# A change to a kernel

A Trainium2 kernel in raw Bass. Each change is traced through the code before it is run; then its result is given, and at the end why.

## The inputs

From the reference program:

~~~python
D_MODEL = 1024
BATCH = 1
SEQ = 1024
DEPTH = 2
GRID_W = 64
CTX_LEN = 256
BRANCH = 256
MIX_WIDTH = 4 * BRANCH
CONV_K = 3
ATT_HEADS = 4
ATT_KV_HEADS = 2
HEAD_DIM = 64
ROPE_THETA = 10000.0
Q_BLOCK = 128
HG_HEADS = 4
HG_DK = BRANCH // HG_HEADS
HG_DV = BRANCH // HG_HEADS
HG_CHUNK = 64
FN_GROUPS = 4
FN_DIM = BRANCH // FN_GROUPS
EPS = 1e-6
IN_SPLITS = (256, 256, 256, 256,
             256, 128, 128, 256,
             256, 256, 256, 256, 256,
             256, 256)
IN_COLS = 3584
DEPTH_2 = 1
N_ATTN_HEADS = 16
QK_NOPE_DIM = 64
QK_ROPE_DIM = 32
V_HEAD_DIM = 64
Q_LORA_RANK = 384
KV_LORA_RANK = 256
ATTN_SCALE = (QK_NOPE_DIM + QK_ROPE_DIM) ** -0.5
N_SSD_HEADS = 16
SSD_HEAD_DIM = 64
SSD_GROUPS = 2
HEADS_PER_GROUP = N_SSD_HEADS // SSD_GROUPS
SSD_STATE = 128
SSD_CONV = 5
SSD_CHUNK = 128
D_INNER = N_SSD_HEADS * SSD_HEAD_DIM
GN = SSD_GROUPS * SSD_STATE
XBC_WIDTH = D_INNER + 2 * GN
ATTN_WIDTH = N_ATTN_HEADS * V_HEAD_DIM
D_FF = 2816
FFN_CONV = 3
def setup_inputs(seed=0):
    out = dict(first_inputs(seed))
    for name, value in second_inputs(seed + 1).items():
        if name != "x":
            out[name + "_2"] = value
    return out
def setup_inputs(seed=0):
    import zlib
    import numpy as np
    out = dict(_drawn_inputs(seed))
    spreads = {}
    factors = {'ctx': 8.0,
     'c_ctx': 6.066,
     'q_norm_g': 8.0,
     'k_norm_g': 8.0,
     'hgrn_lb': 5.538,
     'hgrn_norm_g': 3.657,
     'ctx_2': 3.024,
     'q_norm_2': 8.0,
     'ssd_conv_b_2': 5.704,
     'ssd_d_2': 7.409,
     'ffn_conv_b_2': 8.0}
    for name, (base, spread) in spreads.items():
        noise = np.random.default_rng([zlib.crc32(name.encode()), seed]).standard_normal(out[name].shape)
        drawn = base * np.exp(spread * noise) if base else spread * noise
        out[name] = __import__('jax').numpy.asarray(drawn.astype(out[name].dtype))
    for name, factor in factors.items():
        out[name] = (out[name] * factor).astype(out[name].dtype)
    return out
~~~

## The kernel

This version passes the check below. Parts that the changes do not touch are left out, as marked.

~~~python
import numpy as np
import concourse.bass as bass
import concourse.mybir as mybir
from contextlib import ExitStack
from concourse.alu_op_type import AluOpType as ALU
ACT = mybir.ActivationFunctionType
AX = mybir.AxisListType
F32 = mybir.dt.float32
U32 = mybir.dt.uint32
F32R = mybir.dt.float32r
P = 128
D = 1024
KD = D // P
CTX, LAT = 256, 1024
T = CTX + LAT
NT, CT_, = T // P, CTX // P
BR = 256
EPS = 1e-6
HD = 64
HALF = 512
ALL_BLOCKS = [(0, CTX), (CTX, HALF), (CTX + HALF, HALF)]
LAT_BLOCKS = ALL_BLOCKS[1:]
# ... lines 23 to 37 left out
A_A = A_W + W_SLOTS * W_BYTES
A_B = A_A + NT * D * 4
A_R = A_B + NT * D * 4
A_C = A_R + 77 * 1024
# ... lines 42 to 49 left out
    def sems(self, *names):
        self.n += 1
        return [self.nc.alloc_semaphore(f"{n}_{self.n}") for n in names]
    def done(self, sems):
        self.nc.clear_and_free_semaphores(list(sems))
        self.nc.all_engine_barrier(sem_only=True)
class Layout:
    def __init__(self, k, offset, end):
        self.k, self.o, self.end = k, offset, end
    def __call__(self, name, shape, dt=F32):
        size = int(np.prod(shape[1:])) * 4
        size = (size + 31) // 32 * 32
        assert self.o + size <= self.end, (name, self.o + size - self.end)
        t = self.k.at(name, shape, self.o, dt)
        self.o += size
        return t
class WeightStream:
    def __init__(self, k, chunks, limit, then):
        self.k, self.chunks, self.limit, self.then = k, chunks, limit, then
        self.ring = [k.at(f"w{i}", [P, KD * HALF], A_W + i * W_BYTES) for i in range(W_SLOTS)]
        self.landed = [k.nc.alloc_semaphore(f"weights_landed{i}") for i in range(W_SLOTS)]
        self.products = k.nc.alloc_semaphore("products")
        self.count = 0
        self.end = {}
        self.loaded = 0
        self.taken = 0
    def take(self, n):
        first = self.taken
# ... lines 78 to 81 left out
        _, kt, cols = self.chunks[c]
# ... lines 83 to 98 left out
        src = self.chunks[c][0]
# ... lines 100 to 170 left out
        self.first, self.n_moves = KD, n_moves
# ... lines 172 to 191 left out
    def bank(self, m):
        return self.k.ps[:, 6 + m % 2, :]
# ... lines 194 to 224 left out
        def link(ins):
            ins.then_inc(self.chain, 1)
            n[0] += 1
            dve.wait_ge(self.chain, n[0])
# ... lines 229 to 283 left out
def project_split(k, jobs, *rooms, moves=(), beside=None, banks=8):
    nc, ws, ps = k.nc, k.ws, k.ps
    NX, NW = 2, 3
# ... lines 287 to 343 left out
    def landed(engine, n, upto=99):
# ... lines 345 to 406 left out
                dve.tensor_tensor(xl[i % NX][:, 0:s["tn"]], x_of(s), xh[i % NX][:, 0:s["tn"]].bitcast(F32),
                                  ALU.subtract).then_inc(x_low, 1)
# ... lines 409 to 443 left out
def modulate_normalize(k, tiles, xt, gain):
    nc, ws, ps, d = k.nc, k.ws, k.ps, k.d
    mods, nt = k.mods, len(tiles)
    lay, rows = Layout(k, A_R, A_C), Layout(k, A_B, A_R)
# ... lines 448 to 458 left out
    def bank(n, half):
        return 4 + 2 * (n % 2) + half
    with nc.Block() as block:
        @block.sync
        def _(sp):
            for i, name in enumerate(("c", "c_ctx", "c_2", "c_ctx_2")):
                src = d[name] if len(d[name].shape) == 1 else d[name][0]
# ... lines 466 to 472 left out
        def _(dve):
            def scale(n):
# ... lines 475 to 493 left out
            turned = ps[:, 2, 0:4 * KD].rearrange("p (j q s) -> p j q s", j=2, q=KD)
# ... lines 495 to 559 left out
    k.done(sems + x_in + mods.sems)
class Heads(Beside):
    NH, NQ, HALVES = 6, 4, ((0, 5), (5, 10))
    def __init__(self, k, layer, qkv, qt, kt, v, lay, first):
        self.k, self.layer, self.qkv, self.qt, self.kt, self.v, self.first = k, layer, qkv, qt, kt, v, first
        NH = self.NH
# ... lines 566 to 571 left out
        (self.tables_in, self.chain, self.squared, self.summed, self.mean_done, self.rooted, self.rotated, self.transposed,
         self.out, self.values) = self.sems = k.sems(
# ... lines 574 to 579 left out
    def load(self, sp):
        d, NH = self.k.d, self.NH
        for h in range(NH):
            g = d["q_norm_g"] if h < self.NQ else d["k_norm_g"]
            sp.dma_start(self.gains[:, h, :], g[self.layer:self.layer + 1, :].to_broadcast([P, HD])).then_inc(self.tables_in, 16)
        for t, n in ((self.cos, 0), (self.sin, 1)):
# ... lines 586 to 592 stand in the diff
        stat = self.stat
        for s in range(self.steps):
            for t in self.reduce_at.get(s + 1, ()):
# ... lines 596 to 598 left out
                if t >= 2:
                    act.wait_ge(self.summed, t - 1)
                act.activation(self.sq[t % 2][:, :, :], self.heads(t), ACT.Square).then_inc(self.squared, 1)
# ... lines 602 to 612 stand in the diff
                act.wait_ge(self.mean_done, half + 1)
                act.activation(stat[:, a:b, :], stat[:, a:b, :], ACT.Sqrt).then_inc(self.rooted, 1)
            if s - 2 in self.tile_at:
                t = self.tile_at[s - 2]
                act.wait_ge(self.transposed, t + 1)
                act.copy(self.qt[0:HD, :, t * P:(t + 1) * P],
                         self.k.ps[0:HD, 6, :].rearrange("p (h c) -> p h c", h=self.NQ))
                act.copy(self.kt[0:HD, :, t * P:(t + 1) * P],
                         self.k.ps[0:HD, 7, 0:2 * P].rearrange("p (h c) -> p h c", h=2)).then_inc(self.out, 1)
            yield
    def dve(self, dve, landed):
        n = [0]
        NH, stat = self.NH, self.stat
        def link(ins):
            ins.then_inc(self.chain, 1)
            n[0] += 1
            dve.wait_ge(self.chain, n[0])
# ... lines 630 to 633 left out
        def part(t, p):
# ... lines 635 to 648 left out
            if p == 2:
                link(dve.tensor_tensor(self.t2[:, :, :], x2, c, ALU.mult))
                link(dve.tensor_tensor(x1, o1, self.t1[:, :, :], ALU.subtract))
                dve.tensor_tensor(x2, o2, self.t2[:, :, :], ALU.add).then_inc(self.rotated, 1)
# ... lines 653 to 660 stand in the diff
                if t in (4, 9):
                    a, b = self.HALVES[t // 5]
                    dve.wait_ge(self.summed, t + 1)
                    dve.tensor_scalar(stat[:, a:b, :], stat[:, a:b, :], 1.0 / HD, EPS, ALU.mult, ALU.add
                                      ).then_inc(self.mean_done, 1)
            if s - 1 in self.root_at:
                half = self.root_at[s - 1]
                a, b = self.HALVES[half]
                dve.wait_ge(self.tables_in, 16 * (NH + 2))
# ... lines 670 to 697 left out
def recurrence(k, qk, a, v, o, sums, outputs, lay, mods=None):
    nc, ps, d = k.nc, k.ps, k.d
# ... lines 700 to 703 left out
    first = want.index(True)
# ... lines 705 to 714 left out
    with nc.Block() as block:
# ... lines 716 to 721 left out
        def _(pool):
            def subtract(r, u, g):
# ... lines 724 to 884 left out
        def _(pe):
# ... lines 886 to 918 left out
            def outputs_of(r, u):
# ... lines 920 to 926 left out
                for h in range(4):
                    c, out = h // 2, ps[:, 6 + h % 2, h // 2 * HD:(h // 2 + 1) * HD]
                    pe.matmul(out, r.sc[:, h % 2, c, :], v[:, t, h * HD:(h + 1) * HD], start=(c == 0), stop=False,
                              skip_group_check=True)
# ... lines 931 to 963 left out
def recurrence_norm(k, layer, o, stat, yt, t_from, lay, moves):
    nc, ps, d = k.nc, k.ps, k.d
    gain = lay("gain", [P, 2])
    moved, gain_in, mean_done, rooted, inverted, scaled, transposed, evacuated = sems = k.sems(
# ... lines 968 to 1010 left out
    k.done(sems)
def mixer_layer(k, layer, XT, YT):
# ... lines 1013 to 1019 left out
    def fm(cols, dst, do, toks, ct0=0):
        return dict(mode="fm", x=x, kt=KD, cols=cols, toks=toks, do=do,
                    dst=lambda s, n: dst(s + ct0)[:, toks[n][0]:toks[n][0] + toks[n][1]])
    def tm(cols, dst, do, toks):
        return dict(mode="tm", x=x, kt=KD, cols=cols, toks=toks, do=do, dst=dst)
# ... lines 1025 to 1031 stand in the diff
    rows = [k.at(f"qkv{i}", [P, NT // 2, HALF], yt + 4 * i * T * 4) for i in range(2)]
    def qkv(t, end=None):
        r = rows[t // 5]
        return r[:, t % 5, :] if end is None else r[:, t % 5:t % 5 + end - t, :]
    heads = Heads(k, layer, qkv, qt, kt, v, spare(), KD + 1)
    project_split(k, [tm(HALF, lambda s, n: qkv(n), "copy", all_tiles),
                      fm(BR, lambda c: YT[:, 2 + c, :], "silu", ALL_BLOCKS),
                      dict(fm(HALF, lambda s: gate[:, s % 2, :], "copy", ALL_BLOCKS), second="times_silu",
# ... lines 1040 to 1055 stand in the diff
    done_rows = d["branches"].rearrange("(c p) t -> p c t", p=P)
    project_split(k, [dict(fm(HALF, lambda s: fu[:, s, :] if s < 2 else YT[:, 4 + s, :], "copy", ALL_BLOCKS), silu_from=2)],
                  Layout(k, lay.o, A_C), moves=[(done_rows[:, 2:4, :], YT[:, 2:4, :])], beside=conv)
    lay = Layout(k, A_R + 2 * T * 4, A_C)
    fourier(k, fu, YT, ctx_out, lay, [(done_rows[:, 0:2, :], YT[:, 0:2, :])])
    lay = Layout(k, A_R, A_C)
    a = [lay(f"a{i}", [P, 2, T]) for i in range(2)]
# ... lines 1063 to 1071 left out
                      tm(BR, lambda s, n: v[:, n, :], "copy", all_tiles)],
                  Layout(k, A_B, A_B + 4 * T * 4), Layout(k, lay.o, A_C), beside=gates)
    lay = Layout(k, rest, A_C)
# ... lines 1075 to 1080 left out
def latents_prepare(k, raw, cqT, ckvT, krT, dt, lay, lay2, tables):
    nc, ps, d = k.nc, k.ps, k.d
# ... lines 1083 to 1088 left out
    (in_, squared, mean_done, rooted, chain, scaled, transposed, out_act, out_dve) = sems = k.sems(
# ... lines 1090 to 1123 left out
            def link(ins):
                ins.then_inc(chain, 1)
                n[0] += 1
                dve.wait_ge(chain, n[0])
# ... lines 1128 to 1188 left out
    nc, ps, d = k.nc, k.ps, k.d
# ... lines 1190 to 1194 left out
    ready, copied, swapped, turned, first_half, second_half = sems = k.sems(
        "products_ready", "plain_copied", "swapped", "turned", "first_half", "second_half")
# ... lines 1197 to 1250 left out
        self.sems = k.sems("pair_weights_in0", "pair_weights_in1", "pair_products", "pair_out", "rope_placed",
                           "rows_zeroed", "rows_set", "values_high", "values_low")
# ... lines 1253 to 1255 left out
        self.pv_done, self.q_high, self.q_low, self.k_high, self.k_low = pv_done, q_high, q_low, k_high, k_low
# ... lines 1257 to 1265 left out
        ps, ckvT, cqT = self.k.ps, self.ckvT, self.cqT
# ... lines 1267 to 1287 left out
        ps, Q, Kt, vh = self.k.ps, self.Q, self.Kt, self.V[p % 2][0]
# ... lines 1289 to 1317 left out
        t0 = 4 * (g - 5)
# ... lines 1319 to 1362 left out
        for high, low in V:
# ... lines 1364 to 1370 left out
        self.k, self.dt, self.w_end, self.tot, self.eac, self.acT, self.first = k, dt, w_end, tot, eac, acT, 1
# ... lines 1372 to 1374 left out
        self.ones = lay("ones", [P, P])
        self.ac_high = lay("ac_high", [P, LAT // P, 4, 8], F32R)
        self.split = lay("ac_parts", [P, LAT // P, 4, 4, 8])
# ... lines 1378 to 1382 left out
        for dst, src in ((self.bias, d["ssd_dt_bias_2"]), (self.alog, d["ssd_a_log_2"])):
# ... lines 1384 to 1392 left out
        def link(ins):
            ins.then_inc(self.chain, 1)
            n[0] += 1
            dve.wait_ge(self.chain, n[0])
# ... lines 1397 to 1427 left out
        for half in range(2):
# ... lines 1429 to 1448 left out
        ps = self.k.ps
# ... lines 1450 to 1469 left out
def ssd_scan(k, xs, bt, ct, btm, dt, acT, tri, w_end, tot, eac, y, skip, lay, lay2, room):
    nc, ps, d = k.nc, k.ps, k.d
    NLT = LAT // P
# ... lines 1473 to 1475 left out
    U = NT
    xw = [[room(f"xw{w}{i}", [P, D]) for i in range(2)] for w in range(2)]
    S = [[room(f"s{w}{i}", [P, D]) for i in range(2)] for w in range(2)]
# ... lines 1479 to 1486 left out
     placed, z_ready, exped, w_ready, diag_done, y_out) = sems = k.sems(
# ... lines 1488 to 1661 left out
            def add(t, g, what, done=off_added):
                yt = y[:, t, half(g)]
                if (t, g) in y_at:
                    dve.wait_ge(*y_at[t, g])
                else:
                    first = min(t, NLT - 1 - t)
                    dve.wait_ge(skipped, 4 * first + (2 if t >= NLT // 2 else 0) + g + 1)
                dve.tensor_tensor(yt, what, yt, ALU.add).then_inc(done, 1)
                count[done] += 1
                y_at[t, g] = (done, count[done])
# ... lines 1672 to 1749 left out
def ffn_up(k, XT, G, rooms):
    nc, ps, d, ws = k.nc, k.ps, k.d, k.ws
    NX, NW, NB = 3, 2, LAT // HALF
# ... lines 1753 to 1767 left out
        ws.end[c] = base + PER * (i + 1)
# ... lines 1769 to 1903 left out
    nc, ps, d, ws = k.nc, k.ps, k.d, k.ws
# ... lines 1905 to 1910 left out
    even, odd = lay("even", [P, 2, M]), lay("odd", [P, 2, M])
    both = [[lay(f"sum{i}", [P, 257]), lay(f"difference{i}", [P, 257])] for i in range(2)]
    (tab_in, moved, folded, channels, mid_ready, z_act, z_dve, chain, gated) = sems = k.sems(
        "tables_in", "moved", "folded", "channels", "middle_ready", "z_by_act", "z_by_dve", "dve_chain", "gated")
# ... lines 1915 to 1922 left out
        ws.end[chunk_ctx] = ws.count
# ... lines 1924 to 1928 left out
        ws.end[chunk_lat[b]] = ws.count
    lat = fu[:, :, CTX:T]
    def z_of(n):
        kind, t = items[n]
# ... lines 1933 to 2002 left out
            def link(ins):
                ins.then_inc(chain, 1)
                n[0] += 1
                dve.wait_ge(chain, n[0])
# ... lines 2007 to 2042 left out
    def begin(self, first, last, bank, lay, col=0):
        k, ws = self.k, self.k.ws
        self.first, self.last, self.bank, self.col = first, last, bank, slice(col, col + P)
# ... lines 2046 to 2055 left out
        d, row = self.k.d, i * HALF
        which = 0 if row < 3 * D else 1 if row < M2 else 2
        off = row - (0, 3 * D, M2)[which]
        src = (d["b_mod"][0:1, :], d["b_mod"][1:2, :], d["b_mod_2"][0:1, :])[which]
# ... lines 2060 to 2065 left out
        k, ws, c, j = self.k, self.k.ws, self.chunks[i], i - self.first
        bank = self.bank(j)
# ... lines 2068 to 2081 left out
        k, ws, c, j = self.k, self.k.ws, self.chunks[i], i - self.first
# ... lines 2083 to 2095 left out
class Rooms:
    def __init__(self, *rooms):
        self.rooms = rooms
    def __call__(self, name, shape, dt=F32):
        size = (int(np.prod(shape[1:])) * 4 + 31) // 32 * 32
        room = next(r for r in self.rooms if r.o + size <= r.end)
        return room(name, shape, dt)
# ... lines 2103 to 2106 left out
        self.k, self.y, self.turned, self.gain, self.attn = k, y, turned, gain, attn
# ... lines 2108 to 2116 left out
        self.sems = self.sems + self.z_in
# ... lines 2118 to 2212 left out
def project_normalize(k, y, kt, tiles, sizes, xt, mod_cols, gain, lay, gates, post=None, pre=None, stored=None, beside=None):
    nc, ps, d, ws = k.nc, k.ps, k.d, k.ws
# ... lines 2215 to 2242 left out
    S = len(steps)
# ... lines 2244 to 2258 left out
    sems = k.sems("rows_in", "cols_in", "squared", "rooted", "dve_chain", "scaled", "transposed", "evac_act", "evac_dve",
                  "gate_ready", "x_high", "x_low", "w_high", "w_low", "drained_act", "drained_dve", "gated", "squares_spent")
# ... lines 2261 to 2263 left out
    sems = sems + x_in
    if stored is None:
        stored = k.sems(*[f"sum_stored{i}" for i in range(NS)])
        sems = sems + stored
# ... lines 2268 to 2277 left out
        who, count = drained_of[n]
# ... lines 2279 to 2287 left out
        for kind, j in order:
# ... lines 2289 to 2302 left out
    before = [list(range(nf))] + groups
# ... lines 2304 to 2315 left out
            def link(ins):
                ins.then_inc(chain, 1)
                chained[0] += 1
                dve.wait_ge(chain, chained[0])
                return chained[0]
# ... lines 2321 to 2367 left out
            def add(n):
                w, x = tiles[n], xs[n % NS]
                dve.wait_ge(x_in[n % NS], 16 * (n // NS + 1))
                if w["res"]:
                    if post is not None:
                        dve.wait_ge(gated, n - nf + 1)
                    else:
                        wait_drained(dve, n)
                    step_ready[n, "sum"] = link(dve.tensor_tensor(x[:, :], tmp[(n - nf) % NB][:, :], x[:, :], ALU.add))
                    store_ready[n] = chained[0]
# ... lines 2378 to 2436 left out
                dve.tensor_tensor(xl[i % NX][:, 0:s["tn"]], y(s["kk"], s["t0"], s["tn"]),
                                  xh[i % NX][:, 0:s["tn"]].bitcast(F32), ALU.subtract).then_inc(x_low, 1)
# ... lines 2439 to 2608 left out
                sp.dma_start(xs[n % NS][:, :], tiles[n]["src"]).then_inc(x_in[n % NS], 16)
# ... lines 2610 to 2634 left out
        self.k, self.LB, self.a, self.key, self.first = k, layer > 0, a, key, first
        self.e = [lay(f"e{i}", [P, T]) for i in range(2)]
        self.ones = lay("ones", [P, 1])
        self.lbp = lay("lbp", [P, 2, 4])
        self.g = lay("g", [P, 8, 4])
        self.lb_in, self.dve_chain, self.bounds, self.magnitude, self.shifted, self.act_chain = self.sems = k.sems(
            "bounds_in", "gates_dve_chain", "bounds_ready", "magnitude", "shifted", "gates_act_chain")
# ... lines 2642 to 2651 left out
        def link(ins, sem=self.dve_chain):
            ins.then_inc(sem, 1)
            counts[sem] = counts.get(sem, 0) + 1
            dve.wait_ge(sem, counts[sem])
# ... lines 2656 to 2705 left out
        count = [0]
        def link(ins):
            ins.then_inc(self.act_chain, 1)
            count[0] += 1
            act.wait_ge(self.act_chain, count[0])
# ... lines 2711 to 2756 left out
        self.S = [lay(f"s{n}{i}", [P, 2, HD]) for i in range(2)]
# ... lines 2758 to 2760 left out
        self.bank, self.keys_bank = 2 * direction, 4 + direction
# ... lines 2762 to 2772 left out
        first = self.qk[:, self.direction, self.order[u], :, :]
# ... lines 2774 to 2777 left out
def latent_attention(k, units, lay, scale, pairs):
    nc, ps = k.nc, k.ps
    NPT, NPR, LAG = 2, 4, 3
    kh = [lay(f"k_high{i}", [P, T], F32R) for i in range(2)]
    kl = [lay(f"k_low{i}", [P, T], F32R) for i in range(2)]
    qh = [lay(f"q_high{i}", [P, HALF], F32R) for i in range(2)]
    ql = [lay(f"q_low{i}", [P, HALF], F32R) for i in range(2)]
    prh = [lay(f"probs_high{i}", [P, HALF], F32R) for i in range(NPR)]
    prl = [lay(f"probs_low{i}", [P, HALF], F32R) for i in range(NPR)]
    mx = [lay(f"mx{i}", [P, 4]) for i in range(2)]
    rec = lay("rec", [P, HALF])
    pt = [pairs.krT[:, i * HALF:(i + 1) * HALF] for i in range(NPT)]
# ... lines 2790 to 2793 left out
    U, KEYS = len(units), T // P
    NQ = HALF // P
# ... lines 2796 to 2803 left out
    with nc.Block() as block:
# ... lines 2805 to 2810 left out
            def keys_low(kid, piece):
                w = units[2 * kid]
                a, b = w["rows_max"]
                s = slice(piece * (T // 2), (piece + 1) * (T // 2))
                if piece == 0:
                    pool.wait_ge(k_high, kid + 1)
                    if kid >= 2:
                        pool.wait_ge(st_ready, KEYS * 2 * (kid - 1))
                ins = pool.tensor_tensor(kl[kid % 2][a:b, s], w["k"][a:b, s], kh[kid % 2][a:b, s].bitcast(F32), ALU.subtract)
                ins.then_inc(k_low if piece else k_low_half, 1)
                pool.wait_ge(k_low if piece else k_low_half, kid + 1)
            def queries_low(u):
                w = units[u]
                a, b = w["rows"]
                pool.wait_ge(q_high, u + 1)
                if u >= 2:
                    pool.wait_ge(st_ready, KEYS * (u - 1))
                pool.tensor_tensor(ql[u % 2][a:b, :], w["q"][a:b, :], qh[u % 2][a:b, :].bitcast(F32),
                                   ALU.subtract).then_inc(q_low, 1)
                pool.wait_ge(q_low, u + 1)
# ... lines 2831 to 2856 left out
        def _(pe):
# ... lines 2858 to 2871 left out
            def turn(u):
                r = units[u]["row"]
                pe.wait_ge(maxed, NQ * (u + 1))
                if u >= 1:
                    pe.wait_ge(row_set, u)
                pairs.wait_bank(pe, u)
                for i in range(NQ):
                    mm = pe.matmul(ps[r:r + 1, 3, i * P:(i + 1) * P], mx[u % 2][:, i:i + 1], k.ident[:, :],
                                   start=True, stop=True)
                mm.then_inc(turned, 1)
            def scores(u, i):
                w = units[u]
                r0, r1 = w["rows_max"]
# ... lines 2885 to 2892 left out
                keys = slice(i * P, (i + 1) * P)
                hi, lo = kh[w["kid"] % 2][r0:r1, keys], kl[w["kid"] % 2][r0:r1, keys]
# ... lines 2895 to 2897 left out
            def pv(u, i):
                g = KEYS * u + i
                if i == 0 and u >= 2:
                    pe.wait_ge(normed, u - 1)
                if i == 0:
                    pairs.wait_values(pe, u // 4)
                pe.wait_ge(probs_low, g + 1)
                vh, vl = units[u]["v"](i)
                o = ps[:, 6 + u % 2, :]
                pe.matmul(o, vh, prh[g % NPR][:, :], start=(i == 0), stop=False)
                pe.matmul(o, vl, prh[g % NPR][:, :], start=False, stop=False)
                pe.matmul(o, vh, prl[g % NPR][:, :], start=False, stop=(i == KEYS - 1)).then_inc(pv_done, 1)
# ... lines 2910 to 2973 left out
        def _(dve):
            n = [0]
            pairs.constant_rows(dve)
            def link(ins):
                ins.then_inc(chain, 1)
                n[0] += 1
                dve.wait_ge(chain, n[0])
            def maxima(u, i):
                dve.wait_ge(s_ready, NQ * u + i + 1)
                if i == 0 and u >= 2:
                    dve.wait_ge(turned, u - 1)
                src = ps[:, 0:3, :].rearrange("p a b -> p (a b)")[:, 0:T]
                dve.tensor_reduce(mx[u % 2][:, i:i + 1], src, AX.X, ALU.max).then_inc(maxed, 1)
            def row(u):
                r = units[u]["row"]
                dve.wait_ge(turned, u + 1)
                if u >= 2:
                    dve.wait_ge(st_ready, KEYS * (u - 1))
                dve.wait_ge(q_low, u + 1)
                dve.tensor_scalar(qh[u % 2][r:r + 1, :], ps[r:r + 1, 3, :], -1.0, None, ALU.mult).then_inc(row_high, 1)
                dve.wait_ge(row_high, u + 1)
                dve.scalar_tensor_tensor(ql[u % 2][r:r + 1, :], ps[r:r + 1, 3, :], -1.0,
                                         qh[u % 2][r:r + 1, :].bitcast(F32), ALU.mult, ALU.subtract).then_inc(row_set, 1)
            def normalise(u):
                w = units[u]
                a, b = (64, 0) if w["odd"] else (0, 64)
                bank = 6 + u % 2
                dve.wait_ge(pv_done, KEYS * (u + 1))
                link(dve.reciprocal(rec[a:a + 64, :], ps[b:b + 64, bank, :]))
                dve.tensor_tensor(w["out"], ps[a:a + 64, bank, :], rec[a:a + 64, :], ALU.mult).then_inc(normed, 1)
                dve.wait_ge(normed, u + 1)
            for u in range(U):
                for i in range(NQ):
                    maxima(u, i)
                    if i == 1 and u >= 2:
                        normalise(u - 2)
                row(u)
# ... lines 3011 to 3141 stand in the diff
            def link(ins):
# ... lines 3143 to 3188 stand in the diff
        self.taps = lay("taps", [P, 2, 3])
        self.t = lay("convolved", [P, 2, T])
        self.taps_in, self.chain = self.sems = k.sems("taps_in", "conv_chain")
# ... lines 3192 to 3195 left out
    def dve(self, dve, landed):
        taps, n = self.taps, [0]
        def link(ins):
            ins.then_inc(self.chain, 1)
            n[0] += 1
            dve.wait_ge(self.chain, n[0])
# ... lines 3202 to 3216 left out
def first(k):
# ... lines 3218 to 3224 left out
def build_program(nc, d, out):
    k = K(nc, d, out)
    k.base = (nc.sbuf_base + 31) // 32 * 32
    with ExitStack() as ctx:
# ... lines 3229 to 3233 left out
        scratch = lambda: Layout(k, A_R, A_C)
# ... lines 3235 to 3237 left out
        def rows(name, t):
# ... lines 3239 to 3257 left out
def second_block(k, XA, rows, tile):
# ... lines 3259 to 3279 left out
    Q = [lay(f"q{i}", [P, LAT]) for i in range(2)]
# ... lines 3281 to 3287 left out
    units = []
    for p in range(NH2 // 2):
        for odd in range(2):
            for b in range(2):
                units.append(dict(
                    rows=(0, P) if odd else (0, 96), rows_max=(0, P) if odd else (0, 97), row=32 if odd else 96,
                    odd=odd, nq=HALF, nk=T, q=Q[odd][:, b * HALF:(b + 1) * HALF], k=Kt[odd][:, :], kid=2 * p + odd,
# ... lines 3295 to 3314 left out
    def job(n):
# ... lines 3316 to 3414 left out
~~~

## The check

Each version is built for the chip and then run in the instruction-level simulator with its race detector on. The run must end, and the outputs must be finite and agree with the reference within bounds. A version can fail by a data race, a semaphore race, a deadlock, NaN or inf, wrong values, a read of memory that it has not written, or a refusal by the build. The simulator fills memory that was never written with NaN and refuses most reads of bytes that still belong to an earlier tile.

## Change 1, to the kernel above

~~~diff
--- before.py
+++ after.py
@@ -586,7 +586,7 @@
             sp.dma_start(t[:, :, :], d["rope1"][n].rearrange("(t p) f -> p t f", p=P)).then_inc(self.tables_in, 16)
     def free(self, engine, half):
         engine.wait_ge(self.transposed, self.HALVES[half][1])
-        engine.wait_ge(self.values, 4 * (half + 1))
+        engine.wait_ge(self.values, half + 1)
     def heads(self, t, a=0, b=6):
         return self.qkv(t)[:, a * HD:b * HD].rearrange("p (h e) -> p h e", h=b - a)
     def act(self, act, landed):
@@ -602,11 +602,7 @@
             if s + 1 in self.root_at:
                 half = self.root_at[s + 1]
                 a, b = self.HALVES[half]
-                for g in range(2):
-                    for e in (0, 2):
-                        for t in ((a, b),):
-                            src = self.qkv(a, b)[:, :, (self.NH + g) * HD:(self.NH + g + 1) * HD]
-                            act.copy(self.v[:, a:b, g, e * HD:(e + 1) * HD], src).then_inc(self.values, 1)
+                act.copy(self.v[:, a:b, :], self.qkv(a, b)[:, :, self.NH * HD:(self.NH + 2) * HD]).then_inc(self.values, 1)
             if s in self.root_at:
                 half = self.root_at[s]
                 a, b = self.HALVES[half]
@@ -653,8 +649,6 @@
         for s in range(self.steps):
             if s == 0:
                 dve.memset(self.kt[HD:HD + 1, :, :], 1.0)
-                for g in range(2):
-                    dve.memset(self.v[:, :, g, HD:2 * HD], 1.0)
             for t in self.reduce_at.get(s, ()):
                 dve.wait_ge(self.squared, t + 1)
                 dve.tensor_reduce(stat[:, t, :], self.sq[t % 2][:, :, :], AX.X, ALU.add).then_inc(self.summed, 1)
@@ -1025,7 +1019,7 @@
     lay = Layout(k, A_R, A_C)
     yt = A_A if YT is k.buf[0] else A_B
     qt, kt = lay("qt", [P, 4, T]), lay("kt", [P, 2, T])
-    v = lay("v", [P, NT, 2, 3 * HD])
+    v = lay("v", [P, NT, 2 * HD])
     scratch = lay.o
     spare = lambda: Layout(k, yt + 6 * T * 4, yt + KD * T * 4)
     gate, u = YT[:, 0:2, :], YT[:, 4:6, :]
@@ -1040,16 +1034,12 @@
                            free=lambda engine: heads.free(engine, 0)),
                       dict(fm(HALF, lambda s: u[:, s % 2, :], "copy", ALL_BLOCKS), second="times",
                            free=lambda engine: heads.free(engine, 1))], Layout(k, lay.o, A_C), beside=heads, banks=6)
-    def part(h, t0, tn):
-        g, odd = h // 2, h % 2
-        return dict(odd=odd, v=lambda i: v[:, i, g, odd * HD:odd * HD + P],
-                    out=YT[odd * HD:(odd + 1) * HD, 2 + g, t0:t0 + tn])
-    units = [dict(kid=h // 2, nk=T, q=qt[0:HD, h, t0:t0 + tn], k=kt[:, h // 2, :], parts=[part(h, t0, tn)])
-             for h in range(4) for t0, tn in LAT_BLOCKS]
+    units = [dict(kid=g, nk=T, nq=tn, q=[qt[0:HD, 2 * g + odd, t0:t0 + tn] for odd in range(2)], out=YT[:, 2 + g, t0:t0 + tn])
+             for g in range(2) for t0, tn in LAT_BLOCKS]
     if ctx_out:
-        units += [dict(kid=g, nk=CTX, q=qt[0:HD, 2 * g:2 * g + 2, 0:CTX], k=kt[:, g, :],
-                       parts=[part(2 * g + odd, 0, CTX) for odd in range(2)]) for g in range(2)]
-    branch_attention(k, units, Layout(k, scratch, A_C), spare(), HD ** -0.5)
+        units += [dict(kid=g, nk=CTX, nq=CTX, q=[qt[0:HD, 2 * g + odd, 0:CTX] for odd in range(2)], out=YT[:, 2 + g, 0:CTX])
+                  for g in range(2)]
+    branch_attention(k, units, kt, v, Layout(k, scratch, A_C), spare(), HD ** -0.5)
     lay = Layout(k, A_R, A_C)
     fu = lay("fu", [P, 2, T])
     conv = ConvBranch(k, layer, u, gate, lay)
@@ -3011,131 +3001,210 @@
             for u in range(U - 2, U):
                 normalise(u)
     k.done(sems)
-def branch_attention(k, units, lay, lay2, scale):
+def branch_attention(k, units, kt, v, lay, lay2, scale):
     nc, ps = k.nc, k.ps
-    NPT = 4
-    kh = [lay(f"k_high{i}", [P, T], F32R) for i in range(2)]
-    kl = [lay(f"k_low{i}", [P, T], F32R) for i in range(2)]
-    qh = [lay(f"q_high{i}", [P, HALF], F32R) for i in range(2)]
-    ql = [lay(f"q_low{i}", [P, HALF], F32R) for i in range(2)]
-    pt = [lay2(f"pt{i}", [P, HALF]) for i in range(NPT)]
-    mx = [lay(f"mx{i}", [P, 4]) for i in range(2)]
-    rec = lay2("rec", [P, HALF])
-    (k_high, k_low, q_high, q_low, s_ready, maxed, turned, row_high, row_set, st_ready, exped, pv_done, chain,
-     normed) = sems = k.sems("k_high", "k_low", "q_high", "q_low", "row_scores", "row_maxed", "max_turned",
-                             "max_row_high", "max_row_set", "scores", "probs", "pv", "dve_chain", "normed")
+    NPT, NSB, PART = 6, 3, 2 * P
+    k_all = [lay(f"k_low_high{i}", [P, T], F32R) for i in range(2)]
+    k_one = [lay(f"k_high_one{i}", [P, T], F32R) for i in range(2)]
+    q_two = [[lay(f"q_high_twice{i}{s}", [P, HALF], F32R) for s in range(2)] for i in range(2)]
+    q_row = [[lay(f"q_low_row{i}{s}", [P, HALF], F32R) for s in range(2)] for i in range(2)]
+    mx = [lay(f"mx{i}", [P, 2 * HALF // P], F32R) for i in range(2)]
+    ones = lay("ones", [P, HD])
+    rooms = Rooms(lay2, lay)
+    pt = [kt.rearrange("p g t -> p (g t)")[:, i * HALF:(i + 1) * HALF] for i in range(5)]
+    pt += [rooms(f"pt{i}", [P, HALF])[:, :] for i in range(NPT - len(pt))]
+    acc = [[rooms(f"acc{i}{s}", [P, HALF]) for s in range(2)] for i in range(2)]
+    late = [rooms(f"late{s}", [P, HALF]) for s in range(2)]
+    rec = late[0]
+    (k_high, k_low, k_both, q_high, q_low, set_, s_ready, maxed, st_ready, exped, pv_done, added, late_done,
+     summed, chain, inverted, normed) = sems = k.sems(
+        "k_high", "k_low", "k_both", "q_high", "q_low", "ones_set", "row_scores", "row_maxed",
+        "scores", "probs", "pv", "probs_added", "late_added", "probs_summed", "dve_chain", "sums_inverted", "normed")
+    row_set = [k.sems(*[f"max_row_set{i}{s}" for s in range(2)]) for i in range(2)]
     U = len(units)
-    q0, k0 = [0], [0]
-    for u in units:
-        q0.append(q0[-1] + HALF // P)
-        k0.append(k0[-1] + u["nk"] // P)
-    def piece(tile, a, b, w):
-        t = tile[a:b, :]
-        return t if len(w["parts"]) == 1 else t.rearrange("p (h t) -> p h t", h=len(w["parts"]))
+    steps_of = [w["nk"] // P for w in units]
+    s0, r0 = [0], [0]
+    for w in units:
+        s0.append(s0[-1] + w["nk"] // P)
+        r0.append(r0[-1] + 2 * w["nq"] // P)
+    row_sets = [16 * sum(w["nq"] // P for w in units[u % 2:u + 1:2]) for u in range(U)]
+    STEPS = [(u, i) for u in range(U) for i in range(steps_of[u])]
+    LONG = T // P
+    def tile_no(u, i, s):
+        return 2 * (s0[u] + i) + s
+    def early(u):
+        return steps_of[u] - 2 if steps_of[u] == LONG else steps_of[u]
+    def adds(u):
+        return 2 * (early(u) - 1 + (steps_of[u] == LONG))
+    a0 = [0]
+    for u in range(U):
+        a0.append(a0[-1] + adds(u))
+    def rows_at(u, i):
+        if u + 1 >= U:
+            return []
+        rows = r0[u + 2] - r0[u + 1]
+        if steps_of[u] < LONG:
+            return [2 * i, 2 * i + 1]
+        ends = [0, 1, 2, 4, 5, 6, 8, 8, 8, 8] if rows == 8 else [0, 1, 2, 3, 4, 4, 4, 4, 4, 4]
+        return list(range(ends[i - 1] if i else 0, ends[i]))
+    def row_place(u, r):
+        per = units[u]["nq"] // P
+        return r // per, r % per * P
+    def last_tile(u):
+        return tile_no(u, steps_of[u] - 1, 1)
+    ring, jobs = {}, []
+    for g, (u, i) in enumerate(STEPS):
+        for s in range(2):
+            ring[u, i, s] = len(jobs)
+            jobs.append(("tile", tile_no(u, i, s) + 1))
+        if g % 2 == 0 and g >= 2 and STEPS[g - 2][1] == 0 and STEPS[g - 2][0] >= 1:
+            ring["sum", STEPS[g - 2][0] - 1] = len(jobs)
+            jobs.append(("sum", STEPS[g - 2][0]))
+    for u in (U - 2, U - 1):
+        if ("sum", u) not in ring:
+            ring["sum", u] = len(jobs)
+            jobs.append(("sum", u + 1))
+    def bank(*job):
+        return 3 + ring[job] % NSB
+    def wait_ring(pe, *job):
+        n = ring[job] - NSB
+        if n >= 0:
+            kind, count = jobs[n]
+            pe.wait_ge(exped if kind == "tile" else inverted, count)
     with nc.Block() as block:
         @block.sync
         def _(sp):
-            k.ws.load_until(sp, k.ws.taken)
+            for u, w in enumerate(units):
+                for s in range(2):
+                    per = w["nq"] // P
+                    sp.wait_ge(maxed, r0[u] + (s + 1) * per)
+                    if u >= 2:
+                        sp.wait_ge(st_ready, last_tile(u - 2) + 1)
+                    for j in range(per):
+                        sp.dma_start(q_row[u % 2][s][HD:HD + 1, j * P:(j + 1) * P].bitcast(F32),
+                                     mx[u % 2][:, s * per + j:s * per + j + 1].bitcast(F32)).then_inc(row_set[u % 2][s], 16)
+                if u == 0:
+                    k.ws.load_until(sp, k.ws.taken)
         @block.gpsimd
         def _(pool):
-            split = set()
-            for u, w in enumerate(units):
-                kid = w["kid"]
-                if kid not in split:
-                    split.add(kid)
-                    pool.tensor_copy(kh[kid][0:HD + 1, :], w["k"][0:HD + 1, :]).then_inc(k_high, 1)
-                    pool.wait_ge(k_high, kid + 1)
-                    pool.tensor_tensor(kl[kid][0:HD + 1, :], w["k"][0:HD + 1, :], kh[kid][0:HD + 1, :].bitcast(F32),
-                                       ALU.subtract).then_inc(k_low, 1)
+            n = 0
+            for u in range(U):
                 if u >= 2:
-                    pool.wait_ge(st_ready, k0[u - 1])
-                high, low = piece(qh[u % 2], 0, HD, w), piece(ql[u % 2], 0, HD, w)
-                pool.tensor_copy(high, w["q"]).then_inc(q_high, 1)
-                pool.wait_ge(q_high, u + 1)
-                pool.tensor_tensor(low, w["q"], high.bitcast(F32), ALU.subtract).then_inc(q_low, 1)
+                    pool.wait_ge(summed, u - 1)
+                for i in range(1, early(u)):
+                    for s in range(2):
+                        a, m = acc[u % 2][s][:, 0:units[u]["nq"]], tile_no(u, i, s)
+                        pool.wait_ge(exped, m + 1)
+                        first = a if i > 1 else pt[tile_no(u, 0, s) % NPT][:, 0:units[u]["nq"]]
+                        if i > 1:
+                            pool.wait_ge(added, n - 1)
+                        pool.tensor_tensor(a, first, pt[m % NPT][:, 0:units[u]["nq"]], ALU.add).then_inc(added, 1)
+                        n += 1
+                if steps_of[u] == LONG:
+                    for s in range(2):
+                        pool.wait_ge(late_done, 2 * u + s + 1)
+                        pool.wait_ge(added, n - 1)
+                        pool.tensor_tensor(acc[u % 2][s][:, :], acc[u % 2][s][:, :], late[s][:, :], ALU.add).then_inc(added, 1)
+                        n += 1
         @block.tensor
         def _(pe):
-            def row_scores(u, i):
-                w = units[u]
-                g = q0[u] + i
-                if i == 0:
-                    pe.wait_ge(k_high, w["kid"] + 1)
-                    pe.wait_ge(q_high, u + 1)
+            def row_scores(u, r):
+                w, (s, c) = units[u], row_place(u, r)
+                g = r0[u] + r
+                if r == 0:
+                    pe.wait_ge(k_both, w["kid"] + 1)
+                    pe.wait_ge(k_low, w["kid"] + 1)
+                pe.wait_ge(q_high, 2 * u + s + 1)
                 if g >= 1:
                     pe.wait_ge(maxed, g)
                 for b in range(0, w["nk"], HALF):
                     n = min(HALF, w["nk"] - b)
-                    mm = pe.matmul(ps[:, b // HALF, 0:n], qh[u % 2][0:HD, i * P:(i + 1) * P],
-                                   kh[w["kid"]][0:HD, b:b + n], start=True, stop=True)
+                    mm = pe.matmul(ps[:, b // HALF, 0:n], q_two[u % 2][s][:, c:c + P], k_all[w["kid"]][:, b:b + n],
+                                   start=True, stop=True)
                 mm.then_inc(s_ready, 1)
-            def turn(u):
-                pe.wait_ge(maxed, q0[u + 1])
-                if u >= 1:
-                    pe.wait_ge(row_set, u)
-                for i in range(HALF // P):
-                    mm = pe.matmul(ps[HD:HD + 1, 3, i * P:(i + 1) * P], mx[u % 2][:, i:i + 1], k.ident[:, :],
-                                   start=True, stop=True)
-                mm.then_inc(turned, 1)
-            def scores(u, i):
+            def scores(u, i, s):
                 w = units[u]
-                g = k0[u] + i
                 if i == 0:
-                    pe.wait_ge(k_low, w["kid"] + 1)
-                    pe.wait_ge(q_low, u + 1)
-                    pe.wait_ge(row_set, u + 1)
-                if g >= 2:
-                    pe.wait_ge(exped, g - 1)
-                o = ps[:, 4 + g % 2, :]
+                    pe.wait_ge(q_low, 2 * u + s + 1)
+                    pe.wait_ge(row_set[u % 2][s], row_sets[u])
+                wait_ring(pe, u, i, s)
+                o, nq = ps[:, bank(u, i, s), 0:w["nq"]], w["nq"]
                 keys = slice(i * P, (i + 1) * P)
-                hi, lo = kh[w["kid"]][0:HD + 1, keys], kl[w["kid"]][0:HD + 1, keys]
-                pe.matmul(o, hi, qh[u % 2][0:HD + 1, :], start=True, stop=False)
-                pe.matmul(o, hi, ql[u % 2][0:HD + 1, :], start=False, stop=False)
-                pe.matmul(o, lo, qh[u % 2][0:HD + 1, :], start=False, stop=True).then_inc(st_ready, 1)
+                pe.matmul(o, k_all[w["kid"]][:, keys], q_two[u % 2][s][:, 0:nq], start=True, stop=False)
+                pe.matmul(o, k_one[w["kid"]][0:HD + 1, keys], q_row[u % 2][s][0:HD + 1, 0:nq], start=False, stop=True
+                          ).then_inc(st_ready, 1)
             def pv(u, i):
                 w = units[u]
-                g, n = k0[u] + i, w["nk"] // P
+                pe.wait_ge(exped, tile_no(u, i, 1) + 1)
                 if i == 0 and u >= 2:
                     pe.wait_ge(normed, u - 1)
-                pe.wait_ge(exped, g + 1)
-                m = HALF // len(w["parts"])
-                for j, part in enumerate(w["parts"]):
-                    mm = pe.matmul(ps[:, 6 + u % 2, j * m:(j + 1) * m], part["v"](i), pt[g % NPT][:, j * m:(j + 1) * m],
-                                   start=(i == 0 and j == 0), stop=(i == n - 1), skip_group_check=True)
+                for c in range(0, w["nq"], PART):
+                    for s in range(2):
+                        mm = pe.matmul(ps[s * HD:(s + 1) * HD, 6 + u % 2, c:c + PART], v[:, i, w["kid"] * HD:(w["kid"] + 1) * HD],
+                                       pt[tile_no(u, i, s) % NPT][:, c:c + PART], start=(i == 0 and c == 0),
+                                       stop=(i == steps_of[u] - 1), skip_group_check=True)
                 mm.then_inc(pv_done, 1)
-            len_of = lambda u: units[u]["nk"] // P
-            for i in range(HALF // P):
-                row_scores(0, i)
-            turn(0)
-            for u, w in enumerate(units):
-                n = w["nk"] // P
-                ahead = list(range(HALF // P)) if u + 1 < U else []
-                to_turn = u + 1 < U
-                for i in range(n):
-                    scores(u, i)
-                    if i >= 2:
-                        pv(u, i - 2)
-                    elif u >= 1:
-                        pv(u - 1, len_of(u - 1) - 2 + i)
-                    if ahead and i in (1, 2, 5, 6):
-                        row_scores(u + 1, ahead.pop(0))
-                    elif not ahead and to_turn:
-                        turn(u + 1)
-                        to_turn = False
-                for i in ahead:
-                    row_scores(u + 1, i)
-                if to_turn:
-                    turn(u + 1)
-            for i in range(2):
-                pv(U - 1, len_of(U - 1) - 2 + i)
+            def sums(u):
+                w = units[u]
+                if u == 0:
+                    pe.wait_ge(set_, 1)
+                pe.wait_ge(added, a0[u + 1])
+                wait_ring(pe, "sum", u)
+                for c in range(0, w["nq"], PART):
+                    for s in range(2):
+                        mm = pe.matmul(ps[s * HD:(s + 1) * HD, bank("sum", u), c:c + PART], ones[:, :],
+                                       acc[u % 2][s][:, c:c + PART], start=(c == 0), stop=True, skip_group_check=True)
+                mm.then_inc(summed, 1)
+            for n in range(r0[1]):
+                row_scores(0, n)
+            for g, (u, i) in enumerate(STEPS):
+                for s in range(2):
+                    scores(u, i, s)
+                for n in rows_at(u, i):
+                    row_scores(u + 1, n)
+                if g % 2 == 0 and g >= 2:
+                    for b in (g - 2, g - 1):
+                        pv(*STEPS[b])
+                    if STEPS[g - 2][1] == 0 and STEPS[g - 2][0] >= 1:
+                        sums(STEPS[g - 2][0] - 1)
+            for b in (len(STEPS) - 2, len(STEPS) - 1):
+                pv(*STEPS[b])
+            for u in (U - 2, U - 1):
+                if ring["sum", u] >= ring["sum", U - 1] or steps_of[u] < LONG and u == U - 2:
+                    sums(u)
         @block.scalar
         def _(act):
+            def keys(g):
+                act.copy(k_one[g][0:HD + 1, :], kt[0:HD + 1, g, :]).then_inc(k_high, 1)
+                act.copy(k_all[g][HD:P, :], kt[0:HD, g, :]).then_inc(k_both, 1)
+            def queries(u, s):
+                w = units[u]
+                if u >= 2:
+                    act.wait_ge(st_ready, last_tile(u - 2) + 1)
+                    act.wait_ge(q_low, 2 * (u - 2) + s + 1)
+                act.copy(q_two[u % 2][s][0:HD, 0:w["nq"]], w["q"][s])
+                act.copy(q_two[u % 2][s][HD:P, 0:w["nq"]], w["q"][s]).then_inc(q_high, 1)
+            keys(units[0]["kid"])
+            queries(0, 0)
+            queries(0, 1)
+            keys(1 - units[0]["kid"])
+            act.wait_ge(k_low, 2)
             for u, w in enumerate(units):
-                for i in range(w["nk"] // P):
-                    g = k0[u] + i
-                    act.wait_ge(st_ready, g + 1)
-                    if g >= NPT:
-                        act.wait_ge(pv_done, g - NPT + 1)
-                    act.activation(pt[g % NPT][:, :], ps[:, 4 + g % 2, :], ACT.Exp, scale=scale).then_inc(exped, 1)
+                for i in range(steps_of[u]):
+                    for s in range(2):
+                        m = tile_no(u, i, s)
+                        if u + 1 < U and i == 0:
+                            queries(u + 1, s)
+                        act.wait_ge(st_ready, m + 1)
+                        if m >= NPT:
+                            uu, ii = STEPS[(m - NPT) // 2]
+                            act.wait_ge(pv_done, s0[uu] + ii + 1)
+                            if ii < early(uu):
+                                act.wait_ge(added, a0[uu] + 2 * (max(ii, 1) - 1) + s + 1)
+                            else:
+                                act.wait_ge(late_done, 2 * uu + s + 1)
+                        act.activation(pt[m % NPT][:, 0:w["nq"]], ps[:, bank(u, i, s), 0:w["nq"]], ACT.Exp, scale=scale
+                                       ).then_inc(exped, 1)
         @block.vector
         def _(dve):
             n = [0]
@@ -3143,46 +3212,67 @@
                 ins.then_inc(chain, 1)
                 n[0] += 1
                 dve.wait_ge(chain, n[0])
-            def maxima(u, i):
-                w = units[u]
-                dve.wait_ge(s_ready, q0[u] + i + 1)
-                if i == 0 and u >= 2:
-                    dve.wait_ge(turned, u - 1)
+            def maxima(u, r):
+                w, g = units[u], r0[u] + r
+                dve.wait_ge(s_ready, g + 1)
+                if r == 0 and u >= 2:
+                    for done in row_set[u % 2]:
+                        dve.wait_ge(done, row_sets[u - 2])
                 nb = (w["nk"] + HALF - 1) // HALF
                 src = ps[:, 0:nb, :].rearrange("p a b -> p (a b)")[:, 0:w["nk"]]
-                dve.tensor_reduce(mx[u % 2][:, i:i + 1], src, AX.X, ALU.max).then_inc(maxed, 1)
-            def row(u):
-                dve.wait_ge(turned, u + 1)
+                dve.tensor_reduce(mx[u % 2][:, r:r + 1], src, AX.X, ALU.max, negate=True).then_inc(maxed, 1)
+            def keys_low(g):
+                dve.wait_ge(k_high, g + 1)
+                dve.tensor_tensor(k_all[g][0:HD, :], kt[0:HD, g, :], k_one[g][0:HD, :].bitcast(F32), ALU.subtract
+                                  ).then_inc(k_low, 1)
+            def queries_low(u, s):
+                w = units[u]
+                dve.wait_ge(q_high, 2 * u + s + 1)
                 if u >= 2:
-                    dve.wait_ge(st_ready, k0[u - 1])
-                dve.wait_ge(q_low, u + 1)
-                dve.tensor_scalar(qh[u % 2][HD:HD + 1, :], ps[HD:HD + 1, 3, :], -1.0, None, ALU.mult).then_inc(row_high, 1)
-                dve.wait_ge(row_high, u + 1)
-                dve.scalar_tensor_tensor(ql[u % 2][HD:HD + 1, :], ps[HD:HD + 1, 3, :], -1.0,
-                                         qh[u % 2][HD:HD + 1, :].bitcast(F32), ALU.mult, ALU.subtract).then_inc(row_set, 1)
+                    dve.wait_ge(st_ready, last_tile(u - 2) + 1)
+                dve.tensor_tensor(q_row[u % 2][s][0:HD, 0:w["nq"]], w["q"][s], q_two[u % 2][s][0:HD, 0:w["nq"]].bitcast(F32),
+                                  ALU.subtract).then_inc(q_low, 1)
+            def add_late(u):
+                for s in range(2):
+                    a, b = (tile_no(u, LONG - 2 + j, s) for j in range(2))
+                    dve.wait_ge(exped, b + 1)
+                    if u >= 1:
+                        dve.wait_ge(added, a0[u])
+                    dve.tensor_tensor(late[s][:, :], pt[a % NPT], pt[b % NPT], ALU.add).then_inc(late_done, 1)
             def normalise(u):
                 w = units[u]
-                bank, m = 6 + u % 2, HALF // len(w["parts"])
-                dve.wait_ge(pv_done, k0[u + 1])
-                for j, part in enumerate(w["parts"]):
-                    a, b = (64, 0) if part["odd"] else (0, 64)
-                    c = slice(j * m, (j + 1) * m)
-                    link(dve.reciprocal(rec[a:a + 64, c], ps[b:b + 64, bank, c]))
-                    link(dve.tensor_tensor(rec[a:a + 64, c], rec[a:a + 64, c], part["out"], ALU.mult))
-                    last = dve.tensor_tensor(part["out"], ps[a:a + 64, bank, c], rec[a:a + 64, c], ALU.mult)
-                    if j + 1 < len(w["parts"]):
-                        link(last)
-                last.then_inc(normed, 1)
+                r = rec[:, 0:w["nq"]]
+                dve.wait_ge(summed, u + 1)
+                dve.wait_ge(pv_done, s0[u + 1])
+                dve.reciprocal(r, ps[:, bank("sum", u), 0:w["nq"]]).then_inc(inverted, 1)
+                dve.wait_ge(inverted, u + 1)
+                link(dve.tensor_tensor(r, r, w["out"], ALU.mult))
+                dve.tensor_tensor(w["out"], ps[:, 6 + u % 2, 0:w["nq"]], r, ALU.mult).then_inc(normed, 1)
                 dve.wait_ge(normed, u + 1)
-            for u in range(U):
-                for i in range(HALF // P):
-                    maxima(u, i)
-                    if i == 1 and u >= 2:
-                        normalise(u - 2)
-                row(u)
-            for u in range(max(U - 2, 0), U):
+            dve.memset(ones[:, :], 1.0).then_inc(set_, 1)
+            keys_low(units[0]["kid"])
+            for r in range(r0[1]):
+                maxima(0, r)
+                if r < 2:
+                    queries_low(0, r)
+                if r == 2:
+                    keys_low(1 - units[0]["kid"])
+            normalised = 0
+            for g, (u, i) in enumerate(STEPS):
+                if i == 0 and u >= 1 and steps_of[u - 1] == LONG:
+                    add_late(u - 1)
+                for m in rows_at(u, i):
+                    maxima(u + 1, m)
+                if u + 1 < U and i < 2:
+                    queries_low(u + 1, i)
+                if g % 2 and g >= 3 and STEPS[g - 3][1] == 0 and STEPS[g - 3][0] >= 1:
+                    normalise(STEPS[g - 3][0] - 1)
+                    normalised += 1
+            if steps_of[U - 1] == LONG:
+                add_late(U - 1)
+            for u in range(normalised, U):
                 normalise(u)
-    k.done(sems)
+    k.done(sems + row_set[0] + row_set[1])
 class ConvBranch(Beside):
     def __init__(self, k, layer, u, gate, lay):
         self.k, self.layer, self.u, self.gate, self.first = k, layer, u, gate, 0
~~~

### Trace

1. The diff in order.
 - `Heads.free` waits `values` at `half + 1`.
 - Four ACT copies into `v` become one, and the memset of ones in `v` goes.
 - `v` becomes `[P, NT, 2 * HD]`.
 - Units now hold two heads each.
 - `branch_attention` is rewritten: `k_all`, `k_one`, `q_two`, `q_row`, a DMA for the max row, six `pt` slots (five over `kt`), pool sums in `acc`, `late`, and a PSUM ring in banks 3 to 5.
 - The DVE functions are rewritten and `k.done` also takes `row_set`.

2. `v`. Each half issues one copy with one increment, so `values` reaches 1 and 2, matching `half + 1`. `qkv(5, 10)` gives `rows[1][:, 0:5, :]`, and columns 384:512 fill `v[:, 5:10, :]`. `pv` reads `v[:, i, kid*64:(kid+1)*64]`, which is written. The ones columns are gone, so the sums must come from `ones`, set by the DVE memset and waited by `pe.wait_ge(set_, 1)`.

3. Space. A_R to A_C is 78848 bytes. `qt` 20480, `kt` 10240 and `v` 5120 leave 43008. `k_all` and `k_one` take 20480, `q_two` and `q_row` 16384, `mx` 64, `ones` 256: 37184, leaving 5824. `Rooms` needs seven tiles of 2048; the spare holds 10240, so five, and two (4096) go to `lay`. It fits by 1728 bytes.

4. Does exp destroy `kt` while it is read? `pt[0..4]` cover 5 x 512 = 2560 columns, exactly `kt`. Readers are the ACT `keys` copies and DVE `keys_low`. The copies stand ahead of the exps on ACT, which the Trainium skill's PSUM page calls a strict FIFO. `act.wait_ge(k_low, 2)` covers both DVE reads. DVE reaches its second at r == 2 and needs only `k_high` 2, issued before that wait. No cycle and no overwrite.

5. Score values. `k_all` is low over high and `q_two` is high twice, giving qh(kl+kh). `k_one` is high plus the row of ones (`kt[HD:HD+1]` memset in Heads) against q low and -max. The total is a split product minus the max. Rounding of the max cancels between numerator and sum. All 128 rows are written before reading: `row_scores` waits `k_both`, `k_low` and `q_high`; `scores` adds `q_low` and `row_set`.

6. Max row DMAs. With nq 512, `per` is 4, so each `row_set[u%2][s]` gains 64; `row_sets` for u=0,2,4 is 64, 128, 160 (unit 4 has nq 256). Can DMAs of a later unit fill an earlier wait? SP waits `st_ready` for the last tile of u-2, after PE has passed its wait, and `maxima(u, 0)` waits the old total before `mx` is rewritten and before its DMAs issue. Only full totals are waited, as the DMA page demands. Column s*per+j matches `row_place`. Source and destination both name 128 elements, as F32 on both sides, so no cast is asked of the SP queue.

7. PSUM ring. Context layer: U=6, steps 10,10,10,10,2,2, 44 in all. Sum 0 is placed at g=12, sum 3 at g=42, sums 4 and 5 in the tail. PE issues `sums(3)` at g=42; its tail takes u=4 through `steps_of[4] < LONG`, then u=5. The other layer has U=4: sum 2 at g=32 and only sum 3 in the tail, where u=2 fails both conditions. Issue order equals ring order. The third job after a sum waits `inverted` at u+1, and DVE normalises at g=start+3. Before that DVE needs maxima rows 2 and 3 (only row 2 for a four-row successor), whose row scores PE issues at step 3, ahead of step 4's first tile, which is the one that waits. No deadlock.

8. Rows. For an eight-row successor the ends list gives 0..7; a four-row successor gives 0..3; unit 4 gives [0,1],[2,3] for unit 5. PE and DVE use the same function. Banks 0 to 2 are rewritten only after `maxed` g.

9. `pt` reuse. Tile m needs `pv_done` of three steps earlier. PE at even g has done pv up to g-1; scores of step g need at most the exp of step g-1, hence pv of g-4, already issued. The pool reader: step 0 and 1 tiles need `added` at a0+s+1, step 7 a0+12+s+1. Steps 8 and 9 need `late_done` 2u+s+1, incremented by `add_late` at the start of the next unit. These cover every reader.

10. Pool counts. A long unit makes 7*2+2 = 16 adds; `adds` gives 2*(8-1+1) = 16. A context unit makes 2, and the formula gives 2. The previous add with the same s is index n-2, so `added` at n-1 covers it. `acc` reuse waits `summed` u-1, after `sums(u-2)`.

11. `rec` is `late[0]`. Does `normalise(u)` overwrite it before the pool reads it? It waits `summed` u+1, behind `added` a0[u+1], which includes the late add. `add_late(u+1)` follows it on DVE after `normed`, with `added` waited. In the last unit of the short layer `add_late(3)` precedes `normalise(3)`. Ordered.

12. pv accumulation. For i=0, c=0, both s start; their quadrants are 0-1 and 2-3, so neither clears the other. At c=256 the bits are clear and the write overwrites, by the `has_written` rule of the Trainium skill's PSUM page. Sums do the same. Bank 6+u%2 is reused after `normed` u-1. Output rows s*64 match `YT[:, 2+g, :]`.

13. Query reuse. `queries(u+1)` waits the scores and `q_low` of u-1; `queries_low` waits `st_ready` of u-1 and `q_high`. Partition starts are 0 or 64, and the pool touches only SBUF. DVE's two SBUF inputs always start at partition 0, and `normalise` takes at most one PSUM input per op. Semaphore names and targets are both 17.

14. Forecast. Nothing found fails. The riskiest new access is the exp into `kt`, closed by `act.wait_ge(k_low, 2)`. What remains is the builder's view of the transposing 128-element DMA and of the negated F32R reduce, which the printed lines do not settle. A pass is expected.

Verdict before the run: it passes the check (chance of passing: 80 in 100).

### Result

The version failed with a data race.

~~~text
RaceCondition: Single-core race (core 0)
WRITE(kt_34_705) without proper synchronization with prior op READ(kt_34_705) which is Activation instruction #294, but this WRITE is only synchronized with Activation instructions through #293.
Prior Instruction I-4015 : ACT TensorCopy out=[dt.float32r@k_low_high1_60_2993_set+81920:[[1280, 64], [1, 1280]]] in=[dt.float32@kt_34_705_set+1280:[[2560, 64], [1, 1280]]]  update:S[k_both_81]++1
Current Instruction I-4026 : ACT Activation wait:S[scores_81]>=3 out=[dt.float32@kt_34_705_set+1024:[[2560, 128], [1, 512]]] in=[dt.float32@ps_set+2560:[[4096, 128], [1, 512]], 0, 0.125, 0] func=ActivationFunctionType.Exp  update:S[probs_81]++1
~~~

## Trying a fix

The message names a write to `kt` by ACT instruction I-4026, the exp with `wait:S[scores_81]>=3`. It runs into I-4015, ACT instruction #294, which reads `kt` from column 1280 and increments `k_both`: the second copy of `keys(1)`. Tile 2 goes to `pt[2]`, columns 1024 to 1535, so it reaches into group 1. Its ACT queue order alone does not order that read before the write. `act.wait_ge(k_low, 2)` reaches back through DVE to `k_high` 2, the first copy, #293; PE has waited only for `k_both` 1. Placing `pt` over `kt` set this off. A repair can wait for `k_both` 2 before any exp. Beside the `k_low` wait, one line covers all five overlaid slots.

~~~diff
--- before.py
+++ after.py
@@ -3190,4 +3190,5 @@
             keys(1 - units[0]["kid"])
             act.wait_ge(k_low, 2)
+            act.wait_ge(k_both, 2)
             for u, w in enumerate(units):
                 for i in range(steps_of[u]):
~~~

`keys` runs twice, so `k_both` ends at 2, and both increments stand ahead of the new wait on ACT; it cannot deadlock and no later increment can disturb it. It closes the last read of `kt`, while `k_low` 2 still closes the DVE reads and the `k_high` copies. The recounted reuse of `pt`, `acc`, `late` and `mx` shows no like gap. What remains is a later fault, in the row DMAs or the PSUM ring, that this early race hid. Chance of passing: 86 in 100.

The patched version passed the check.

The run confirms that one wait for `k_both` 2 ahead of the exps removes the race, and that the counts, spaces, row DMAs and PSUM ring behind it pass the check; the patched version was not run on a chip. The patch cures the fault with a real completion wait. It keeps the whole change. The try asked for the wait before any exp, which is wider than the fault: tiles 0 and 1 write columns 0 to 1023, all in group 0, and the last copy reads group 1, from column 1280. The wait is needed only from the exp of tile 2 on; placed ahead of the loop, it also holds back the first two exps.

## Why change 1 failed

The deciding rule comes from the message: on ACT, a compute write must be synchronised with an earlier compute read even on its own engine. Before the change no exp wrote `kt`, since the `pt` tiles had room of their own in `lay2`. The run does not show whether a chip would give wrong values here. The Trainium skill's PSUM page calls the ScalarE queue strict FIFO, and its VectorE page measures stale same-engine reads after writes; the race here is a write after a read.

The trace in hindsight. Step 4 went wrong. It listed the ACT `keys` copies as readers of `kt`, then closed them with "The copies stand ahead of the exps on ACT", taking strict FIFO as proof of completion. Only the two DVE reads were matched to a semaphore.

The code shows the gap: `keys` increments `k_high` first and `k_both` second, and `keys_low` waits only `k_high`. The only printed waiter on `k_both` in the failing version is `row_scores`, at `kid + 1`. Elsewhere the kernel puts waits between dependent operations of one engine through `link`, a sign that queue order is not enough.

Step 14 repeated the error by naming `act.wait_ge(k_low, 2)` as the closing line and placing the remaining risk in the DMA and the negated reduce. The patched version keeps both and passes.

To carry over. When a change reuses a buffer as scratch, list every earlier reader, those on the writing engine included, and find for each a wait that rests on that reader's own increment or, on a compute engine, on the increment of a later compute instruction of the same engine, or an explicit drain that covers it. A wait that rests only on the instruction just before the reader does not cover it.
